# Transformer layer: two gated feed-forward blocks around two sparse attention branches

A Trainium2 kernel in raw Bass, and a series of changes to it. Each change is traced through the code, then its result is given.

`weight_plan` cuts all weights into tiles and each tile into units; the sync engine loads tiles into three `raw` slots, `split_hi` on the scalar engine and `split_lo` on the vector engine write each unit's high and low parts to one of four `whi`/`wlo` slots, and PE's `unit` multiplies them with the activations' high and low parts. In a feed-forward layer `pair` handles one of `FB` = 22 hidden blocks: PE forms the gate and up products in PSUM, the vector engine scales them and multiplies them after the scalar engine's Silu, and the result is stored as `hhi` and `hlo`. The last block has only `FTAIL` = 64 columns; its gate and up columns share one unit, its low part lies in rows 64:128 of `hhi`, and `tail_block` multiplies it in `down_turn`. Counting semaphores such as `raw_in`, `w_hi`, `w_lo`, `unit_done`, `pair_free` and `h_lo` order the engines, with turn offsets inside the `Fori` loops.

## The inputs

The reference program's inputs, by name, type and shape:

~~~text
x_prompt: float32 [1, 256, 1024]
x_sample: float32 [8, 4, 1024]
cache_k_a: float32 [1, 20, 128, 1, 64]
cache_v_a: float32 [1, 20, 128, 1, 64]
cache_kidx_a: float32 [1, 20, 128, 64]
cache_k_b: float32 [1, 20, 128, 2, 64]
cache_v_b: float32 [1, 20, 128, 2, 64]
page_table: int32 [8, 2]
ffn1_norm: float32 [1, 1024]
ffn1_w_in: float32 [1, 1024, 5504]
ffn1_w_out: float32 [1, 2752, 1024]
mix_norm: float32 [1, 1024]
w_in: float32 [1, 1024, 4040]
q_norm_a: float32 [1, 64]
k_norm_a: float32 [1, 64]
q_norm_b: float32 [1, 64]
k_norm_b: float32 [1, 64]
gate_bias: float32 [1, 2048]
w_up_a: float32 [1, 512, 1024]
w_up_b: float32 [1, 512, 1024]
w_out: float32 [1, 1024, 1024]
ffn2_norm: float32 [1, 1024]
ffn2_w_in: float32 [1, 1024, 5504]
ffn2_w_out: float32 [1, 2752, 1024]
~~~

## The kernel

This version passes the check below. Parts that the changes do not touch are left out, as marked.

~~~python
from contextlib import ExitStack
import numpy as np
import concourse.bass as bass
from concourse import mybir
F32 = mybir.dt.float32
F32R = mybir.dt.float32r
BF16 = mybir.dt.bfloat16
I32 = mybir.dt.int32
ALU = mybir.AluOpType
ACT = mybir.ActivationFunctionType
AX = mybir.AxisListType.X
P = 128
EPS = 1e-6
ROPE_THETA = 10000.0
NEG = -float(2.0 ** 100)
TAKEN = -3.0e38
TAKEN_LIMIT = -2.0e38
NP_TOK, N_SEQ, N_NEW = 256, 8, 4
NS_TOK = N_SEQ * N_NEW
N = NP_TOK + NS_TOK
PAST = 256
PAGE = 128
NPG = PAST // PAGE
HD = 64
HEADS = 8
TOPK_PROMPT = NP_TOK // 4
TOPK_SAMPLE = (PAST + N_NEW) // 4
NK_S = PAST + NS_TOK
D = 1024
KB = D // P
DFF = 2752
FB = -(-DFF // P)
FTAIL = DFF - (FB - 1) * P
TC = 256
NR, NU = 3, 4
AHEAD = NU
C_ID, C_SWAP, C_BLK, C_ONE = 0, P, 2 * P, 3 * P
C_COS, C_SIN = 4 * P, 4 * P + N
C_CAUSAL = C_SIN + N
C_MASKS = C_CAUSAL + 2 * P
C_EXP = C_MASKS + NK_S
C_EXPT = C_EXP + 2 * P
C_HSEL = C_EXPT + 2 * NS_TOK
C_ALL = C_HSEL + HEADS
def shape_constants():
# ... lines 46 to 48 left out
    pos = np.concatenate([np.arange(NP_TOK), np.tile(PAST + np.arange(N_NEW), N_SEQ)]).astype(np.float32)
    ang = (pos[None, :] * inv[:, None]).astype(np.float32)
    c[:, C_COS:C_COS + N] = np.tile(np.cos(ang), (4, 1))
    c[:, C_SIN:C_SIN + N] = np.tile(np.concatenate([-np.sin(ang), np.sin(ang)]), (2, 1))
# ... lines 53 to 68 left out
    return c
def weight_plan():
    tiles, units, first = [], [], {}
    def ffn(f):
        first[f"G{f}"] = len(tiles), len(units)
        w = f"ffn{f}_w_in"
        for t in range(FB // 2 - 1):
            n = len(tiles)
            for c0 in (0, DFF):
                tiles.append([(0, P, 0, KB, 0, TC, w, 0, c0 + TC * t)])
            for m in range(2):
                for g in range(2):
                    units.append((n + g, m * P, P, KB))
        n = len(tiles)
        for c0, width in (((FB - 2) * P, P), ((FB - 1) * P, FTAIL)):
            tiles.append([(0, P, 0, KB, 0, 2 * width, w, 0, (c0, c0 + width))])
        for m in range(2):
            for g in range(2):
                units.append((n + g, m * P, P, KB))
        first[f"D{f}"] = len(tiles), len(units)
        w = f"ffn{f}_w_out"
        for c in range(D // TC):
            for k0 in range(0, FB, KB):
                kb = min(KB, FB - k0)
                n = len(tiles)
                full = kb - (k0 + kb == FB)
                tiles.append([(0, P, 0, full, 0, TC, w, k0 * P, c * TC)])
                if full < kb:
                    tiles[-1] += [(s * FTAIL, FTAIL, full, 1, 0, TC, w, (FB - 1) * P, c * TC) for s in range(2)]
                units.extend((n, m * P, P, kb) for m in range(2))
    def one(*cols):
        tiles.append([(0, P, 0, KB, a, w, "w_in", 0, s) for a, w, s in cols])
    ffn(1)
    first["P"] = len(tiles), len(units)
    wqa, wk, wq = 0, HD, HEADS * HD
# ... lines 104 to 120 left out
    one((0, TC, wqa + P))
    one((0, P, wqa + 3 * P), (P, P, ga))
    for g in range(7):
        one((0, TC, ga + P + g * TC))
    one((0, P, ga + 15 * P))
    base = first["P"][0]
    for u in range(33):
        units.append((base + u // 2, (u % 2) * P, HD + HEADS if u == 8 else P, KB))
    first["U"] = len(tiles), len(units)
    for c in range(D // TC):
        n = len(tiles)
        tiles.append([(0, P, 0, 4, 0, TC, "w_up_a", 0, c * TC)]
                     + [(s * HD, HD, 4, 4, 0, TC, "w_up_b", s * 4 * HD, c * TC) for s in range(2)])
        units.extend((n, m * P, P, KB) for m in range(2))
# ... lines 135 to 141 left out
U_QI, U_KA, U_KI, U_KB, U_VB, U_VW, U_QB, U_QA, U_GATE, U_END = 0, 4, 5, 6, 7, 8, 9, 13, 17, 33
NORMED = [U_KA, U_KB] + list(range(U_QB, U_QA + 4))
LAST_QUERY = {U_KB: 0, U_QB + 3: 1, U_QA + 3: 2}
ROTATED = [u for u in range(U_GATE) if u not in (U_VB, U_VW)]
GAIN_OF = {U_KA: 41, U_KB: 43} | {u: 42 for u in range(U_QB, U_QB + 4)} | {u: 40 for u in range(U_QA, U_QA + 4)}
GAIN_ROWS = 44
IDX, MOBA, DSA = 0, 1, 2
N_STEPS = 24
STEPS_OF_SLOT = {12 + i: [2 * i, 2 * i + 1] for i in range(4)} | {u: [u - 9] for u in range(17, U_END)}
KEY_SLOTS = {u: (2 * u - 2, 2 * u - 1) for u in range(1, 7)}
TOK_SLOT = 11
ROT_DELAY = 3
CHORE_SLOT, CHORES_PER_SLOT = 20, 3
def step_kind(m):
    kind, a = divmod(m, 8)
    return (kind, 1, a) if a < 4 else (kind, 0, a - 4) if a < 6 else (kind, 2, a - 6)
def step_heads(form, i):
    return (i // 2, [2 * (i % 2), 2 * (i % 2) + 1], 2 * P) if form == 1 else (i, [0, 1, 2, 3], P)
def out_group(m):
    kind, form, i = step_kind(m)
    g = (kind - 1) * 3 + {1: 0, 0: 1, 2: 2}[form]
    return g, i == {1: 3, 0: 1, 2: 1}[form]
def build(nc, a, o):
# ... lines 165 to 173 left out
    with ctx:
        sems = {}
        def sem(name):
            sems[name] = ctx.enter_context(nc.semaphore(name))
            return sems[name]
        here = [-(-nc.sbuf_base // 128) * 128]
        def sb(name, shape, dt=F32, at=None):
            size = int(np.prod(shape[1:])) * (2 if dt == BF16 else 4)
            where = here[0] if at is None else at
            t = nc.alloc_sbuf_tensor_at(name, shape, dt, offset=where)
            if at is None:
                here[0] += -(-size // 32) * 32
            return t, where
        def new(name, shape, dt=F32):
            return sb(name, shape, dt)[0]
# ... lines 189 to 252 left out
        ps = [ctx.enter_context(nc.psum_tensor(f"ps{i}", [P, 512], F32)) for i in range(8)]
        zloc = ([qi[:, i, :] for i in range(4)] + [kv[:, i, :] for i in range(5)]
                + [qb[:, i, :] for i in range(4)] + [qa[:, i, :] for i in range(4)])
        KT_OF = {IDX: 0, MOBA: 1, DSA: 2}
        Q_OF = {IDX: qi, MOBA: qb, DSA: qa}
        K_OF = {IDX: kv[:, 1, :], MOBA: kv[:, 2, :], DSA: kv[:, 0, :]}
        c_ = lambda at, n, rows_=P: cst[0:rows_, at:at + n]
        raw_in = [sem(f"raw_in{i}") for i in range(NR)]
        tail_in = sem("tail_in")
        up_b_done, a_gated, b_gated, x_rest_in = [sem(s) for s in "up_b_done a_gated b_gated x_rest_in".split()]
        (const_in, consts_in, x_in, rows_in, ptab_in, pages_in, out_done, gains_T, gains_ready, scaled_gains, masks_ready,
         xT_done, x_ready, squares_ready, ms_done, root_ready, rstd_ready, scaled, n_hi, n_lo,
         w_hi, w_lo, unit_done, gate_scaled, up_scaled, silu_done, pair_free, prod_ready, h_hi, h_lo, down_evac, keysT_done, keysT_act, keysT_dve,
         z_ready, zsq_ready, zg_ready, zms_done, zroot_ready, zrstd_ready, zn_ready, swapped, rot_ready, rot_cos, z_final, tok_T, tok_ready, wexp_ps, wexp_ready,
         qz_ready, qz_zero, logits_done, max_done, soft_done, idx_acc, score_ps, score_ready, sel_ready, rinv_ready,
# ... lines 268 to 276 left out
        LOOP_TILES, LOOP_UNITS, LOOP_PAIRS = 6, 12, 6
        G_LOOPS = FB // 2 // 3
        G_HEAD = 2
        D_LOOPS = D // TC // 2
        FIRST_SPLITS = {4: (0,), 7: (1,), 8: (2, 3)}
        MS_AFTER = (2, 1)
        MS_BANK = (7, 0, 7)
        BANKS_FREE = 3
        DOWN_FREE = 3
        TAIL_IN = 33
        UP_A_BANK = (0, 1, 4, 5)
        UP_B_BANK = (7, 6, 2, 3)
        KEYS_BANK = (3, 0)
        def landed_per_turn(n):
            return landed[n + LOOP_TILES] - landed[n]
        def keys_of(g):
            return kt[:, g // 4, :, :].rearrange("p b k -> p (b k)")[:, (g % 4) * 512:(g % 4 + 1) * 512]
        def index_among(u, those):
            return those.index(u)
        def sample_columns(ap, kind, s):
            order = "p (b s m t) -> p s m b t" if kind == MOBA else "p (b m s t) -> p s m b t"
            return ap.rearrange(order, b=N_SEQ, m=4, s=2, t=N_NEW)[:, s]
        def z_bank(u):
            return (6, 7, 1, 2)[u] if u < 4 else 6 + u % 2
        def last_of_bank(u):
            return u - 2 if u >= 6 else u - 4
        def out_views(t, bank, kind, form):
            if form < 2:
                return [(t[:, :, form * P:(form + 1) * P], bank[:, :].rearrange("p (m q) -> p m q", m=4))]
            halves = [slice(s * HD, (s + 1) * HD) for s in range(2)]
            return [(t[h, :, NP_TOK:N].rearrange("p m (b t) -> p m b t", t=N_NEW),
                     sample_columns(bank[h, 0:2 * P], kind, s)) for s, h in enumerate(halves)]
        block = ctx.enter_context(nc.Block())
        @block.sync
        def _(sp):
            def load(n, it=None, turns=1):
                if n >= NR:
                    free = max(tile_split[n - NR + LOOP_TILES * i] - LOOP_UNITS * i for i in range(turns))
                    free = free if it is None else free + LOOP_UNITS * it
                    sp.wait_ge(w_hi, free)
                    sp.wait_ge(w_lo, free)
                for p0, np_, k0, nk, c0, w, name, r0, s0 in tiles[n]:
                    if isinstance(s0, tuple):
                        for g, landed_sem in ((0, raw_in[n % NR]), (1, tail_in)):
                            src = a[name][:, g * DFF + s0[0]:g * DFF + s0[1]].rearrange("(k p) c -> p k c", p=P)
                            sp.dma_start(raw[:, n % NR, :, g * (w // 2):(g + 1) * (w // 2)], src).then_inc(landed_sem, 16)
                        continue
                    src = a[name][r0:r0 + nk * np_, :]
                    if it is None:
                        src = src[:, s0:s0 + w]
                    else:
                        step = tiles[n + LOOP_TILES][0][8] - tiles[n][0][8]
                        src = src[:, bass.ds(it * step + s0, w)]
                    sp.dma_start(raw[p0:p0 + np_, n % NR, k0:k0 + nk, c0:c0 + w],
                                 src.rearrange("(k p) c -> p k c", p=np_)).then_inc(raw_in[n % NR], 16)
            sp.dma_start(xtok[0:NS_TOK, 2, :], a["x_sample"].rearrange("b t d -> (b t) d")).then_inc(x_in, 16)
            for cols, x_part_in in ((slice(0, D // 2), x_in), (slice(D // 2, D), x_rest_in)):
                sp.dma_start(xtok[:, 0:2, cols], a["x_prompt"].rearrange("b (t p) d -> p (b t) d", p=P)[:, :, cols])\
                    .then_inc(x_part_in, 16)
            for f in (1, 2):
                g0, d0 = first[f"G{f}"][0], first[f"D{f}"][0]
                for n in range(LOOP_TILES):
                    load(g0 + n)
                with sp.Fori(0, G_LOOPS - 1) as it:
                    for n in range(LOOP_TILES):
                        load(g0 + LOOP_TILES + n, it, G_LOOPS - 1)
                for n in range(G_LOOPS * LOOP_TILES, 2 * (FB // 2)):
                    load(g0 + n)
                with sp.Fori(0, D_LOOPS) as it:
                    for n in range(LOOP_TILES):
                        load(d0 + n, it, D_LOOPS)
                if f == 1:
                    for n in range(first["P"][0], first["G2"][0]):
                        load(n)
            yp, ys = o["y_prompt"].rearrange("b (t p) d -> p (b t) d", p=P), o["y_sample"].rearrange("b t d -> (b t) d")
            for k0, k1 in ((0, 4), (4, 6), (6, KB)):
                sp.wait_ge(y_ready, k1)
                cols = slice(k0 * P, k1 * P)
                sp.dma_start(yp[:, :, cols], ytok[:, 0:2, cols]).then_inc(out_done, 16)
                sp.dma_start(ys[:, cols], ytok[0:NS_TOK, 2, cols]).then_inc(out_done, 16)
            sp.wait_ge(out_done, 16 * 16)
        @block.gpsimd
        def _(pool):
            pool_ops = [0]
            def squares(r, ready, base):
                n = pool_ops[0]
                for k in range(KB + 1):
                    if k < KB:
                        pool.wait_ge(ready, base + k + 1)
                        if k >= 3:
                            pool.wait_ge(pool_chain, n + 2 * k - 2)
                        dst = sq_block[k % 2] if k else ssq
                        nc.gpsimd.tensor_tensor(dst, x[:, k, :], x[:, k, :], ALU.mult).then_inc(pool_chain, 1)
                    if k >= 2:
                        pool.wait_ge(pool_chain, n + 2 * k - 2)
# ... lines 372 to 374 left out
            squares(0, x_ready, 0)
            nc.gpsimd.dma_start(ptab[:], a["page_table"].rearrange("a b -> (a b)")[None, :]).then_inc(ptab_in, 16)
            pool.wait_ge(ptab_in, 16)
            n_pool = a["cache_k_a"].shape[1]
# ... lines 379 to 393 left out
            def sample_queries(kind):
                if kind == IDX:
                    pool.wait_ge(keysT_done, 12)
                    nc.gpsimd.memset(qz[:], 0.0).then_inc(qz_zero, 1)
                    pool.wait_ge(qz_zero, 1)
                for s in range(2):
                    half = slice(s * HD, (s + 1) * HD)
                    dst = sample_columns(qz[half, kind, :], kind, s)
                    src = Q_OF[kind][half, :, NP_TOK:N].rearrange("p m (b t) -> p m b t", t=N_NEW)
                    nc.gpsimd.tensor_copy(dst, src).then_inc(qz_ready, 1)
                    pool.wait_ge(qz_ready, 2 * kind + s + 1)
            def weigh(m):
                kind, form, i = step_kind(m)
                nh, w = {1: (2, 2 * P), 0: (4, P), 2: (1, NK_S)}[form]
                pool.wait_ge(rinv_ready, m - 7)
                pool.wait_ge(soft_done, m + 1)
                pv = probs[:, m % 2, 0:nh * w].rearrange("p (h k) -> p h k", h=nh)
                r = rinv[:, 4 * m:4 * m + nh].unsqueeze(2).to_broadcast([P, nh, w])
                nc.gpsimd.tensor_tensor(pv, pv, r, ALU.mult).then_inc(probs_ready, 1)
# ... lines 413 to 443 left out
        def _(act):
            act.dma_start(cst[:, 0:P], a["constants"][:, 0:P]).then_inc(const_in, 16)
            act.dma_start(rows[:], a["gain_rows"]).then_inc(rows_in, 16)
            def split_hi(v, it=0):
                n, c0, w, nk = units[v]
                step = 0 if isinstance(it, int) else landed_per_turn(n)
                act.wait_ge(raw_in[n % NR], landed[n] + step * it)
                if v >= NU:
                    act.wait_ge(unit_done, v - NU + 1 + LOOP_UNITS * it)
                nc.scalar.activation(whi[:, v % NU, 0:nk, 0:w], raw[:, n % NR, 0:nk, c0:c0 + w], ACT.Copy)\
                    .then_inc(w_hi, 1)
            preloads = [0]
            def preload(function):
                c = 5 + preloads[0]
                preloads[0] += 1
                nc.scalar.activation(eps_col[:, c:c + 1], eps_col[:, 0:1], function)
            def root(r):
                act.wait_ge(ms_done, r + 1)
                nc.scalar.activation(rms, ps[MS_BANK[r]][:, 0:N], ACT.Sqrt, bias=eps_col[:, 0:1]).then_inc(root_ready, 1)
            def norm_hi(r, k, it=0):
                act.wait_ge(scaled, KB * r + k + 1 + 4 * it)
                at = slice(k, k + 1) if isinstance(it, int) else bass.ds(4 * it + k, 1)
                nc.scalar.activation(nhi[:, at, :], tmp[:, k % 2, :, :], ACT.Copy).then_inc(n_hi, 1)
            for k in range(KB + 1):
                if k < KB:
# ... lines 469 to 474 left out
                if k == 3:
                    act.dma_start(cst[:, P:], a["constants"][:, P:]).then_inc(consts_in, 16)
            act.wait_ge(masks_ready, 1)
            def pair(f, p, it=0):
                v = first[f"G{f}"][1] + 2 * p + 1
                gp = (f - 1) * FB + p
                w = P if p < FB - 1 else FTAIL
                if p == 0:
                    split_hi(v - 1 + AHEAD)
                    split_hi(v + AHEAD)
                    preload(ACT.Sqrt)
                    root(0 if f == 1 else 2)
                    preload(ACT.Silu)
                act.wait_ge(gate_scaled, gp + 1 + LOOP_PAIRS * it)
                nc.scalar.activation(act_tmp[0:w, p % 2, 0, :], act_tmp[0:w, p % 2, 0, :], ACT.Silu).then_inc(silu_done, 1)
                if p:
                    split_hi(v - 1 + AHEAD, it)
                    if p == LOOP_PAIRS:
                        act.wait_ge(tail_in, 32 * (f - 1) + 1 + 32 * it)
                    split_hi(v + AHEAD, it)
                act.wait_ge(prod_ready, gp + 1 + LOOP_PAIRS * it)
                at = slice(p, p + 1) if isinstance(it, int) else bass.ds(LOOP_PAIRS * it + p, 1)
                nc.scalar.activation(hhi[0:w, at, :], tmp[0:w, p % 2, :, :], ACT.Copy).then_inc(h_hi, 1)
            def gate_up(f):
                for p in range(G_HEAD):
                    pair(f, p)
                with act.Fori(0, G_LOOPS) as it:
                    for p in range(G_HEAD, G_HEAD + LOOP_PAIRS):
                        pair(f, p, it)
                for p in range(G_HEAD + G_LOOPS * LOOP_PAIRS, FB):
                    pair(f, p)
            def down_turn(it):
                v0 = first["D1"][1]
                for j in range(LOOP_UNITS):
                    if j % 6 >= 4:
                        norm_hi(1, 2 * (j // 6) + j % 6 - 4, it)
                    split_hi(v0 + j + AHEAD, it)
# ... lines 512 to 548 left out
            def outputs_hi(m):
                if 8 <= m - 2 < N_STEPS and out_group(m - 2)[1]:
                    g = out_group(m - 2)[0]
                    kind, form, _ = step_kind(m - 2)
                    act.wait_ge(pv_done, m - 2 - 8 + 1)
                    dst_t = bhi if kind == MOBA else ahi
                    for dst, src in out_views(dst_t, ps[5 - g % 2], kind, form):
                        ins = nc.scalar.activation(dst, src, ACT.Copy)
                    ins.then_inc(out_hi, 1)
            for u in range(U_END):
# ... lines 559 to 562 left out
                if u == TOK_SLOT:
# ... lines 564 to 568 left out
                    for name, c0, w in (("k_a", 0, 64), ("kidx", 64, 64), ("k_b", 128, 128), ("v_b", 256, 128), ("v_a", 384, 64)):
                        act.dma_start(o[f"new_{name}_p"], tok[:, 0:2, c0:c0 + w]).then_inc(out_done, 16)
                        act.dma_start(o[f"new_{name}_s"], tok[0:NS_TOK, 2, c0:c0 + w]).then_inc(out_done, 16)
                split_hi(vp + u + AHEAD)
                for m in STEPS_OF_SLOT.get(u, []):
# ... lines 574 to 577 left out
                if u - 1 in NORMED:
                    i = index_among(u - 1, NORMED)
                    act.wait_ge(zms_done, i + 1)
                    if i >= 2:
                        act.wait_ge(zn_ready, i - 1)
                    nc.scalar.activation(roots[:, i % 2, :], ps[5][:, 0:N], ACT.Sqrt, bias=eps_col[:, 0:1]).then_inc(zroot_ready, 1)
                    if i == len(NORMED) - 1:
                        preload(ACT.Exp)
                if u in NORMED:
# ... lines 587 to 589 left out
                    if i >= 2:
                        act.wait_ge(zms_done, i - 1)
                    nc.scalar.activation(act_tmp[:, i % 2, 0, :], z, ACT.Square).then_inc(zsq_ready, 1)
                    act.wait_ge(zsq_ready, i + 1)
                    nc.scalar.activation(z, z, ACT.Copy, scale=gains[:, GAIN_OF[u]:GAIN_OF[u] + 1]).then_inc(zg_ready, 1)
# ... lines 595 to 603 left out
            def gate(j):
                for b in (j, 8 + j):
                    act.wait_ge(z_ready, U_GATE + b + 1)
                    nc.scalar.activation(gates[:, b, :], gates[:, b, :], ACT.Sigmoid,
                                         bias=gains[:, 24 + b:25 + b]).then_inc(sig_ready, 1)
# ... lines 609 to 614 left out
            for j in range(8):
                split_hi(vu + j + AHEAD)
                act.wait_ge(m_scaled, j + 1)
                nc.scalar.activation(mhi[:, j, :], tmp[:, j % 2, 0, :], ACT.Copy).then_inc(m_hi, 1)
                if j < 4:
                    gate(j + 4)
# ... lines 621 to 630 left out
        def _(dve):
            chained = [0]
            def link(ins):
                chained[0] += 1
                ins.then_inc(dve_chain, 1)
                dve.wait_ge(dve_chain, chained[0])
            def split_lo(v, it=0):
                n, c0, w, nk = units[v]
                dve.wait_ge(w_hi, v + 1 + LOOP_UNITS * it)
                nc.vector.tensor_tensor(wlo[:, v % NU, 0:nk, 0:w], raw[:, n % NR, 0:nk, c0:c0 + w],
                                        whi[:, v % NU, 0:nk, 0:w].bitcast(F32), ALU.subtract).then_inc(w_lo, 1)
            nc.vector.memset(eps_col[:, 0:1], EPS).then_inc(masks_ready, 1)
            nc.vector.memset(eps_col[:, 1:2], 0.0).then_inc(pair_free, BANKS_FREE)
            nc.vector.memset(eps_col[:, 2:3], 0.0).then_inc(down_evac, DOWN_FREE)
            nc.vector.memset(eps_col[:, 3:4], 0.0).then_inc(tail_in, TAIL_IN)
            dve.wait_ge(gains_T, 1)
            nc.vector.tensor_copy(gains[:], ps[0][:, 0:GAIN_ROWS]).then_inc(gains_ready, 1)
            dve.wait_ge(gains_ready, 1)
            for c in (40, 42):
                nc.vector.tensor_scalar(gains[:, c:c + 1], gains[:, c:c + 1], HD ** -0.5, None, ALU.mult).then_inc(scaled_gains, 1)
            def scale(r, k, ready, base, it=0):
                dve.wait_ge(ready, base + k + 1 + 4 * it)
                if isinstance(it, int):
                    at, g = slice(k, k + 1), slice(8 * r + k, 8 * r + k + 1)
                    if k >= 2:
                        dve.wait_ge(n_lo, KB * r + k - 1)
                else:
                    at, g = bass.ds(4 * it + k, 1), bass.ds(4 * it + 8 * r + k, 1)
                    dve.wait_ge(n_lo, KB * r + k - 1 + 4 * it)
                nc.vector.tensor_scalar(tmp[:, k % 2, :, :], x[:, at, :], gains[:, g], None, ALU.mult).then_inc(scaled, 1)
            def norm_lo(r, k, it=0):
                dve.wait_ge(n_hi, KB * r + k + 1 + 4 * it)
                at = slice(k, k + 1) if isinstance(it, int) else bass.ds(4 * it + k, 1)
                nc.vector.tensor_tensor(nlo[:, at, :], tmp[:, k % 2, :, :], nhi[:, at, :].bitcast(F32),
                                        ALU.subtract).then_inc(n_lo, 1)
            def inverse_rms(r):
                dve.wait_ge(root_ready, r + 1)
                link(nc.vector.reciprocal(rstd[:], rms))
# ... lines 669 to 675 left out
            dve.wait_ge(consts_in, 16)
            nc.vector.tensor_copy(idb[:], c_(C_ID, P)).then_inc(masks_ready, 1)
            nc.vector.tensor_copy(causalb[:], c_(C_CAUSAL, 2 * P)).then_inc(masks_ready, 1)
            def pair(f, p, it=0):
                v = first[f"G{f}"][1] + 2 * p + 1
                gp = (f - 1) * FB + p
                bank, up_bank, w, up = ps[2 * (p % 3)], ps[2 * (p % 3) + 1], P, slice(0, P)
                if p == FB - 1:
                    up_bank, w, up = bank, FTAIL, slice(FTAIL, 2 * FTAIL)
                if p == 0:
                    split_lo(v - 1 + AHEAD)
                    split_lo(v + AHEAD)
                    inverse_rms(0 if f == 1 else 2)
                dve.wait_ge(unit_done, v + 1 + LOOP_UNITS * it if p != FB - 2 else v + 3)
                nc.vector.tensor_tensor(act_tmp[0:w, p % 2, 0, :], bank[0:w, 0:N], rstd[0:w, :],
                                        ALU.mult).then_inc(gate_scaled, 1)
                if gp >= 2:
                    dve.wait_ge(h_lo, gp - 1 + LOOP_PAIRS * it)
                nc.vector.tensor_tensor(tmp[0:w, p % 2, 0, :], up_bank[up, 0:N], rstd[up, :],
                                        ALU.mult).then_inc(pair_free, 1)
                if p:
                    split_lo(v - 1 + AHEAD, it)
                dve.wait_ge(silu_done, gp + 1 + LOOP_PAIRS * it)
                dve.wait_ge(pair_free, gp + 1 + BANKS_FREE + LOOP_PAIRS * it)
                nc.vector.tensor_tensor(tmp[0:w, p % 2, 0, :], act_tmp[0:w, p % 2, 0, :], tmp[0:w, p % 2, 0, :],
                                        ALU.mult).then_inc(prod_ready, 1)
                if p:
                    split_lo(v + AHEAD, it)
                dve.wait_ge(h_hi, gp + 1 + LOOP_PAIRS * it)
                at = slice(p, p + 1) if isinstance(it, int) else bass.ds(LOOP_PAIRS * it + p, 1)
                dst = hlo[:, at, :] if p < FB - 1 else hhi[FTAIL:2 * FTAIL, at, :]
                nc.vector.tensor_tensor(dst, tmp[0:w, p % 2, :, :], hhi[0:w, at, :].bitcast(F32),
                                        ALU.subtract).then_inc(h_lo, 1)
            def gate_up(f):
                for p in range(G_HEAD):
                    pair(f, p)
                with dve.Fori(0, G_LOOPS) as it:
                    for p in range(G_HEAD, G_HEAD + LOOP_PAIRS):
                        pair(f, p, it)
                for p in range(G_HEAD + G_LOOPS * LOOP_PAIRS, FB):
                    pair(f, p)
            def down_turn(f, it, q0=0):
                v0 = first[f"D{f}"][1] + 6 * q0
                for j in range(LOOP_UNITS):
                    q, i = divmod(j, 6)
                    if i >= 4:
                        m = i - 4
                        dve.wait_ge(unit_done, v0 + j + 1 + LOOP_UNITS * it)
                        k = 2 * (q0 + q) + m
                        xk = x[:, k:k + 1, :] if isinstance(it, int) else x[:, bass.ds(4 * it + k, 1), :]
                        bank = ps[(6, 4)[q % 2] + m]
                        nc.vector.scalar_tensor_tensor(xk, bank[:, 0:N].unsqueeze(1), 0.5, xk, ALU.mult, ALU.add)\
                            .then_inc(down_evac, 1)
                        if f == 1:
                            scale(1, k, down_evac, DOWN_FREE, it)
                            norm_lo(1, k, it)
                    if f == 1 and i == 4:
                        continue
                    if f == 1 and i == 5:
                        split_lo(v0 + j - 1 + AHEAD, it)
                    if v0 + j + AHEAD < len(units):
                        split_lo(v0 + j + AHEAD, it)
                    if f == 2 and i == 2 and q0 + q:
                        for k in (2 * (q0 + q) - 2, 2 * (q0 + q) - 1):
                            y_out(k)
# ... lines 741 to 746 left out
            def top_k(work, rounds, final, mask, kind_final):
                r = work.shape[0]
                def one_round(n):
                    link(nc.vector.max(best[0:r, :], work[:]))
                    if n == rounds - 1 and kind_final:
                        link(nc.vector.memset(best[0:r, kind_final:8], TAKEN))
                    link(nc.vector.match_replace(work[:], best[0:r, :], work[:], TAKEN))
                def finish():
                    link(nc.vector.tensor_scalar(work[:], work[:], TAKEN_LIMIT, NEG, ALU.is_gt, ALU.mult))
                    nc.vector.tensor_tensor(final[:], work[:], mask, ALU.add).then_inc(sel_ready, 1)
                return [lambda n=n: one_round(n) for n in range(rounds)] + [finish]
# ... lines 758 to 760 left out
            def attend(m):
                if 8 <= m < N_STEPS:
# ... lines 763 to 765 left out
                    nc.vector.tensor_reduce(nmax[:, 4 * m:4 * m + nh], ps[m % 2][:, 0:nh * w].rearrange("p (h k) -> p h k", h=nh),
                                            AX, ALU.max, negate=True).then_inc(max_done, 1)
                if m == 8:
                    dve.wait_ge(score_ps, 2)
# ... lines 770 to 793 left out
            def outputs_lo(m):
                if 8 <= m - 2 < N_STEPS and out_group(m - 2)[1]:
                    g = out_group(m - 2)[0]
                    kind, form, _ = step_kind(m - 2)
                    dve.wait_ge(out_hi, g + 1)
                    lo_t, hi_t = (blo, bhi) if kind == MOBA else (alo, ahi)
                    for (dst, src), (hi, _) in zip(out_views(lo_t, ps[5 - g % 2], kind, form),
                                                   out_views(hi_t, ps[5 - g % 2], kind, form)):
                        ins = nc.vector.tensor_tensor(dst, src, hi.bitcast(F32), ALU.subtract)
                    ins.then_inc(out_lo, 1)
            for u in range(U_END):
# ... lines 805 to 814 left out
                if u == 0:
                    split_lo(vp + AHEAD)
                    inverse_rms(1)
                dve.wait_ge(unit_done, vp + u + 1)
                bank = ps[z_bank(u)]
                if u < U_GATE:
                    w = units[vp + u][2]
                    nc.vector.tensor_tensor(zloc[u][0:w], bank[0:w, 0:N], rstd[0:w, :], ALU.mult).then_inc(z_ready, 1)
                else:
                    nc.vector.tensor_tensor(gates[:, u - U_GATE, :], bank[:, 0:N], rstd[:], ALU.mult).then_inc(z_ready, 1)
                if u:
                    split_lo(vp + u + AHEAD)
# ... lines 827 to 859 left out
            def merged_lo(j):
                dve.wait_ge(m_hi, j + 1)
                nc.vector.tensor_tensor(mlo[:, j, :], tmp[:, j % 2, 0, :], mhi[:, j, :].bitcast(F32), ALU.subtract).then_inc(m_lo, 1)
            def gate_b(j):
                dve.wait_ge(sig_ready, 2 * j + 2)
                dve.wait_ge(up_b_done, j + 1)
                nc.vector.tensor_tensor(gates[:, 8 + j, :], gates[:, 8 + j, :], ps[UP_B_BANK[j % 4]][:, 0:N],
                                        ALU.mult).then_inc(b_gated, 1)
# ... lines 868 to 872 left out
            for j in range(8):
                dve.wait_ge(unit_done, vu + j + 1)
                nc.vector.tensor_tensor(gates[:, j, :], gates[:, j, :], ps[UP_A_BANK[j % 4]][:, 0:N],
                                        ALU.mult).then_inc(a_gated, 1)
                dve.wait_ge(a_gated, j + 1)
                dve.wait_ge(b_gated, j + 1)
                nc.vector.tensor_tensor(tmp[:, j % 2, 0, :], gates[:, j, :], gates[:, 8 + j, :], ALU.add).then_inc(m_scaled, 1)
                if j < 6:
                    split_lo(vu + j + AHEAD)
# ... lines 882 to 887 left out
            for j in range(8):
                dve.wait_ge(unit_done, vo + j + 1)
                nc.vector.tensor_tensor(x[:, j, :], ps[7 - j % 2][:, 0:N], x[:, j, :], ALU.add).then_inc(o_evac, 1)
                scale(2, j, o_evac, 0)
# ... lines 892 to 897 left out
            def y_out(k):
                dve.wait_ge(yT_done, k + 1)
                bank = ps[k % 2]
                nc.vector.tensor_copy(ytok[:, 0:2, k * P:(k + 1) * P], bank[:, 0:2 * P].rearrange("p (t c) -> p t c", t=2))
                nc.vector.tensor_copy(ytok[0:NS_TOK, 2, k * P:(k + 1) * P], bank[0:NS_TOK, 2 * P:3 * P]).then_inc(y_ready, 1)
            for turn in range(D_LOOPS):
                down_turn(2, 0, 2 * turn)
            for k in range(KB - 2, KB):
                y_out(k)
        @block.tensor
        def _(pe):
            def unit(v, out, xs, it=0, kl=None, start=True, stop=True, wait_x=None, done=None, count=1):
                n, c0, w, nk = units[v]
                pe.wait_ge(w_lo, v + 1 + LOOP_UNITS * it)
                ks = range(nk) if kl is None else kl
                for i, k in enumerate(ks):
                    if wait_x:
                        wait_x(k)
                    hi, lo, r = xs(k)
                    h, l = whi[0:r, v % NU, k, 0:w], wlo[0:r, v % NU, k, 0:w]
                    nc.tensor.matmul(out[0:w, 0:N], h, hi, start=start and i == 0, stop=False)
                    nc.tensor.matmul(out[0:w, 0:N], h, lo, start=False, stop=False)
                    ins = nc.tensor.matmul(out[0:w, 0:N], l, hi, start=False, stop=stop and done is not False and i == len(ks) - 1)
                if done is not False:
                    ins.then_inc(unit_done if done is None else done, count)
            def tail_block(v, out):
                n, _, _, nk = units[v]
                nc.tensor.matmul(out[:, 0:N], whi[:, v % NU, nk - 1, :], hhi[:, FB - 1, :], start=False, stop=False)
                nc.tensor.matmul(out[:, 0:N], wlo[0:FTAIL, v % NU, nk - 1, :], hhi[0:FTAIL, FB - 1, :],
                                 start=False, stop=True).then_inc(unit_done, 1)
            ident = c_(C_ID, P)
            pe.wait_ge(const_in, 16)
            pe.wait_ge(rows_in, 16)
            nc.tensor.transpose(ps[0][:, 0:GAIN_ROWS], rows[:], cst[0:GAIN_ROWS, C_ID:C_ID + GAIN_ROWS]).then_inc(gains_T, 1)
            for k in range(KB):
                if k == 0:
# ... lines 934 to 943 left out
            def mean_square(r):
                if r == 0:
                    pe.wait_ge(consts_in, 16)
                pe.wait_ge(squares_ready, r + 1)
                nc.tensor.matmul(ps[MS_BANK[r]][:, 0:N], c_(C_ONE, P), ssq, start=True, stop=True).then_inc(ms_done, 1)
            normed = lambda k: (nhi[:, k, :], nlo[:, k, :], P)
            def pair(f, p, it=0, r=None):
                v = first[f"G{f}"][1] + 2 * p
                pe.wait_ge(pair_free, (f - 1) * FB + p + 1 + LOOP_PAIRS * it)
                for g in range(2):
                    wait_x = (lambda k: pe.wait_ge(n_lo, KB * r + k + 1)) if r is not None and g == 0 else None
                    unit(v + g, ps[2 * (p % 3) + g], normed, it, wait_x=wait_x)
                    if p < G_HEAD and 2 * p + g == MS_AFTER[f - 1]:
                        mean_square((0, 2)[f - 1])
            def gate_up(f, r):
                for p in range(G_HEAD):
                    pair(f, p, r=r if p == 0 else None)
                with pe.Fori(0, G_LOOPS) as it:
                    for p in range(G_HEAD, G_HEAD + LOOP_PAIRS):
                        pair(f, p, it)
                v = first[f"G{f}"][1] + 2 * (FB - 2)
                for i, (p, g) in enumerate(((FB - 2, 0), (FB - 1, 0), (FB - 2, 1))):
                    if g == 0:
                        pe.wait_ge(pair_free, (f - 1) * FB + p + 1)
                    unit(v + i, ps[2 * (p % 3) + g], normed, count=1 if i < 2 else 2)
            def down_turn(f, it, q0=0, between=None):
                v = first[f"D{f}"][1] + 6 * q0
                for q in range(2):
                    pe.wait_ge(down_evac, KB * (f - 1) + 2 * (q0 + q) + DOWN_FREE - 2 + 4 * it)
                    for t in range(3):
                        pe.wait_ge(h_lo, (f - 1) * FB + min(FB, KB * (t + 1)))
                        for m in range(2):
                            hidden = lambda k, t=t: (hhi[:, KB * t + k, :], hlo[:, KB * t + k, :], P)
                            unit(v + 6 * q + 2 * t + m, ps[(6, 4)[q] + m], hidden, it, start=t == 0, stop=t == 2,
                                 kl=range(KB if t < 2 else FB - 1 - 2 * KB), done=None if t < 2 else False)
                            if t == 2:
                                tail_block(v + 6 * q + 2 * t + m, ps[(6, 4)[q] + m])
                        if between:
                            between(3 * q + t, it)
            def keys_T(g):
                if g == 0:
                    pe.wait_ge(pages_in, 16 * 7 * N_SEQ * NPG)
                if g == 1:
                    pe.wait_ge(root_ready, 2)
                if g >= 2:
                    pe.wait_ge((keysT_act, keysT_dve)[g % 2], g // 2)
                for j in range(4):
                    ins = nc.tensor.transpose(ps[KEYS_BANK[g % 2]][:, j * P:(j + 1) * P], kraw[:, g // 4, (g % 4) * 4 + j, :], ident)
                ins.then_inc(keysT_done, 1)
# ... lines 993 to 1038 left out
            def sample_scores():
                pe.wait_ge(wexp_ready, 2)
                for g in range(2):
                    pe.wait_ge(soft_done, 6 + g + 1)
                    nc.tensor.matmul(ps[3][0:NS_TOK, 0:NK_S], wexp[:, g, :], probs[:, g, 0:NK_S],
                                     start=g == 0, stop=g == 1).then_inc(score_ps, 1)
# ... lines 1045 to 1063 left out
            def outputs(m):
                if 8 <= m < N_STEPS:
# ... lines 1066 to 1072 left out
                    if n == 0:
                        pe.wait_ge(zroot_ready, len(NORMED))
                    if g == 1 and i == 0:
                        pe.wait_ge(rot_ready, len(ROTATED))
                    pT = probsT[:, n % 2, :]
                    if form == 2:
# ... lines 1079 to 1105 left out
            for u in range(U_END):
                for m in STEPS_OF_SLOT.get(u, []):
                    logits(m)
                if u == TOK_SLOT:
                    pe.wait_ge(z_final, index_among(U_KB, ROTATED) + 1)
                    pe.wait_ge(z_ready, U_VW + 1)
                    for t in range(3):
                        r = P if t < 2 else NS_TOK
# ... lines 1114 to 1117 left out
                if u >= 4:
                    pe.wait_ge(z_ready, last_of_bank(u) + 1)
                wait_x = (lambda k: pe.wait_ge(n_lo, KB + k + 1)) if u == 0 else None
                unit(vp + u, ps[z_bank(u)], normed, wait_x=wait_x)
                if u == 0:
                    mean_square(1)
                if u - 1 in NORMED:
                    i = index_among(u - 1, NORMED)
                    pe.wait_ge(zsq_ready, i + 1)
                    if i:
                        pe.wait_ge(zroot_ready, i)
                    nc.tensor.matmul(ps[5][:, 0:N], c_(C_BLK, P), act_tmp[:, i % 2, 0, :], start=True, stop=True).then_inc(zms_done, 1)
                if u - ROT_DELAY in ROTATED:
                    i = index_among(u - ROT_DELAY, ROTATED)
# ... lines 1132 to 1179 left out
            def y_T(k):
                pe.wait_ge(down_evac, DOWN_FREE + KB + k + 1)
                if k >= 2:
                    pe.wait_ge(y_ready, k - 1)
                for t in range(3):
                    r = P if t < 2 else NS_TOK
                    ins = nc.tensor.transpose(ps[k % 2][0:r, t * P:(t + 1) * P], x[:, k, t * P:t * P + r], ident)
                ins.then_inc(yT_done, 1)
            def y_T_before(q):
                for k in (2 * q - 2, 2 * q - 1):
                    y_T(k)
# ... lines 1191 to 1194 left out
INPUTS = ("x_prompt x_sample cache_k_a cache_v_a cache_kidx_a cache_k_b cache_v_b page_table ffn1_w_in "
          "ffn1_w_out w_in w_up_a w_up_b w_out ffn2_w_in ffn2_w_out").split()
WIDE_GAINS = "ffn1_norm mix_norm ffn2_norm gate_bias".split()
HEAD_GAINS = "q_norm_a k_norm_a q_norm_b k_norm_b".split()
LAYER_WEIGHTS = "ffn1_w_in ffn1_w_out w_in w_up_a w_up_b w_out ffn2_w_in ffn2_w_out".split()
def kernel(**inputs):
# ... lines 1201 to 1204 left out
    for name in INPUTS:
        v = np.ascontiguousarray(inputs[name])
        arrays[f"in_{name}"] = v
        a[name] = nc.dram_tensor(f"in_{name}", v.shape, mybir.dt.from_np(v.dtype), kind="ExternalInput").ap()
# ... lines 1209 to 1211 left out
    rows += [np.tile(np.asarray(inputs[n]).reshape(1, HD), (1, 2)) for n in HEAD_GAINS]
    arrays["in_gain_rows"] = np.ascontiguousarray(np.concatenate(rows))
    a["gain_rows"] = nc.dram_tensor("in_gain_rows", (GAIN_ROWS, P), F32, kind="ExternalInput").ap()
    arrays["in_constants"] = shape_constants()
    a["constants"] = nc.dram_tensor("in_constants", (P, C_ALL), F32, kind="ExternalInput").ap()
# ... lines 1217 to 1221 left out
    for name, shape in returned:
        t = nc.dram_tensor(f"out_{name}", shape, F32, kind="ExternalOutput").ap()
# ... lines 1224 to 1232 left out
~~~

## The check

Each version is built for the chip and then run in the instruction-level simulator with its race detector on. The run must end, and the outputs must be finite and agree with the reference within bounds. A version can fail by a data race (a PSUM bank conflict among them), a semaphore race, a deadlock, NaN or inf, wrong values, a read of memory that it has not written, or a refusal by the build. The simulator fills memory that was never written with NaN and refuses most reads of bytes that still belong to an earlier tile.

## Change 1, to the kernel above

~~~diff
--- before.py
+++ after.py
@@ -485,9 +485,12 @@
                     preload(ACT.Sqrt)
                     root(0 if f == 1 else 2)
                     preload(ACT.Silu)
+                if p == FB - 2:
+                    split_hi(v - 1 + AHEAD)
+                    split_hi(v + AHEAD)
                 act.wait_ge(gate_scaled, gp + 1 + LOOP_PAIRS * it)
                 nc.scalar.activation(act_tmp[0:w, p % 2, 0, :], act_tmp[0:w, p % 2, 0, :], ACT.Silu).then_inc(silu_done, 1)
-                if p:
+                if p not in (0, FB - 2):
                     split_hi(v - 1 + AHEAD, it)
                     if p == LOOP_PAIRS:
                         act.wait_ge(tail_in, 32 * (f - 1) + 1 + 32 * it)
@@ -686,6 +689,9 @@
                     split_lo(v - 1 + AHEAD)
                     split_lo(v + AHEAD)
                     inverse_rms(0 if f == 1 else 2)
+                if p == FB - 2:
+                    split_lo(v - 1 + AHEAD)
+                    split_lo(v + AHEAD)
                 dve.wait_ge(unit_done, v + 1 + LOOP_UNITS * it if p != FB - 2 else v + 3)
                 nc.vector.tensor_tensor(act_tmp[0:w, p % 2, 0, :], bank[0:w, 0:N], rstd[0:w, :],
                                         ALU.mult).then_inc(gate_scaled, 1)
@@ -693,13 +699,13 @@
                     dve.wait_ge(h_lo, gp - 1 + LOOP_PAIRS * it)
                 nc.vector.tensor_tensor(tmp[0:w, p % 2, 0, :], up_bank[up, 0:N], rstd[up, :],
                                         ALU.mult).then_inc(pair_free, 1)
-                if p:
+                if p not in (0, FB - 2):
                     split_lo(v - 1 + AHEAD, it)
                 dve.wait_ge(silu_done, gp + 1 + LOOP_PAIRS * it)
                 dve.wait_ge(pair_free, gp + 1 + BANKS_FREE + LOOP_PAIRS * it)
                 nc.vector.tensor_tensor(tmp[0:w, p % 2, 0, :], act_tmp[0:w, p % 2, 0, :], tmp[0:w, p % 2, 0, :],
                                         ALU.mult).then_inc(prod_ready, 1)
-                if p:
+                if p not in (0, FB - 2):
                     split_lo(v + AHEAD, it)
                 dve.wait_ge(h_hi, gp + 1 + LOOP_PAIRS * it)
                 at = slice(p, p + 1) if isinstance(it, int) else bass.ds(LOOP_PAIRS * it + p, 1)
@@ -961,11 +967,8 @@
                 with pe.Fori(0, G_LOOPS) as it:
                     for p in range(G_HEAD, G_HEAD + LOOP_PAIRS):
                         pair(f, p, it)
-                v = first[f"G{f}"][1] + 2 * (FB - 2)
-                for i, (p, g) in enumerate(((FB - 2, 0), (FB - 1, 0), (FB - 2, 1))):
-                    if g == 0:
-                        pe.wait_ge(pair_free, (f - 1) * FB + p + 1)
-                    unit(v + i, ps[2 * (p % 3) + g], normed, count=1 if i < 2 else 2)
+                for p in range(G_HEAD + G_LOOPS * LOOP_PAIRS, FB):
+                    pair(f, p)
             def down_turn(f, it, q0=0, between=None):
                 v = first[f"D{f}"][1] + 6 * q0
                 for q in range(2):
@@ -973,11 +976,10 @@
                     for t in range(3):
                         pe.wait_ge(h_lo, (f - 1) * FB + min(FB, KB * (t + 1)))
                         for m in range(2):
-                            hidden = lambda k, t=t: (hhi[:, KB * t + k, :], hlo[:, KB * t + k, :], P)
-                            unit(v + 6 * q + 2 * t + m, ps[(6, 4)[q] + m], hidden, it, start=t == 0, stop=t == 2,
-                                 kl=range(KB if t < 2 else FB - 1 - 2 * KB), done=None if t < 2 else False)
-                            if t == 2:
-                                tail_block(v + 6 * q + 2 * t + m, ps[(6, 4)[q] + m])
+                            xs = lambda k, t=t: (hhi[0:FTAIL if KB * t + k == FB - 1 else P, KB * t + k, :],
+                                                 hlo[0:FTAIL if KB * t + k == FB - 1 else P, KB * t + k, :],
+                                                 FTAIL if KB * t + k == FB - 1 else P)
+                            unit(v + 6 * q + 2 * t + m, ps[(6, 4)[q] + m], xs, it, start=t == 0, stop=t == 2)
                         if between:
                             between(3 * q + t, it)
             def keys_T(g):
~~~

The change has PE run the last two gate/up blocks through `pair`, moves the splits of pair `FB - 2` earlier on both engines, and has `down_turn` take the tail block as an ordinary block of `FTAIL` rows. Two things are to be checked: whether each bank that the vector engine's `pair` reads holds the unit it expects, and whether `hlo[0:FTAIL, FB - 1, :]` is written before `down_turn` reads it.

For `f = 1`, `weight_plan` makes units 40 to 43 gate 20, the packed gate 21 and up 21, up 20, and an unfilled column range. PE's `pair` puts 40 and 41 into `ps[4]` and `ps[5]`, then 42 and 43 into `ps[0]` and `ps[1]`. The vector engine's `pair` still takes up 20 from `ps[5]` and both tail products from the two halves of `ps[0]`. Four increments bring `unit_done` to 44, so its waits pass and it multiplies the wrong units.

For `p = 21` the line `dst = hlo[:, at, :] if p < FB - 1 else hhi[FTAIL:2 * FTAIL, at, :]` chooses `hhi`, and that write raises `h_lo` to 22. In `down_turn` at `t == 2` PE waits for `h_lo` >= 22. `unit` then runs `k` from 0 to 5, and at `k = 5` the block is 21, so `lo` is `hlo[0:64, 21, :]`.

The count came from a write to another buffer, so PE reads part of `hlo` that was never written. This read lies in the first layer, before any output exists to be compared, so it is met before the wrong banks matter.

Verdict: it reads memory that it has not written, or goes out of bounds.

Result: the version read memory that it had not written, or went out of bounds.

~~~text
RuntimeError: Attempt to read data for sbuf tensor hlo_56 (id: 13) accessed memory that's uninitialized
~~~

## Change 2, to the kernel above

~~~diff
--- before.py
+++ after.py
@@ -691,7 +691,7 @@
                                         ALU.mult).then_inc(gate_scaled, 1)
                 if gp >= 2:
                     dve.wait_ge(h_lo, gp - 1 + LOOP_PAIRS * it)
-                nc.vector.tensor_tensor(tmp[0:w, p % 2, 0, :], up_bank[up, 0:N], rstd[up, :],
+                nc.vector.tensor_tensor(tmp[0:w, p % 2, 0, :], ps[2 * (p % 3) + 1][0:w, 0:N], rstd[0:w, :],
                                         ALU.mult).then_inc(pair_free, 1)
                 if p:
                     split_lo(v - 1 + AHEAD, it)
@@ -703,8 +703,7 @@
                     split_lo(v + AHEAD, it)
                 dve.wait_ge(h_hi, gp + 1 + LOOP_PAIRS * it)
                 at = slice(p, p + 1) if isinstance(it, int) else bass.ds(LOOP_PAIRS * it + p, 1)
-                dst = hlo[:, at, :] if p < FB - 1 else hhi[FTAIL:2 * FTAIL, at, :]
-                nc.vector.tensor_tensor(dst, tmp[0:w, p % 2, :, :], hhi[0:w, at, :].bitcast(F32),
+                nc.vector.tensor_tensor(hlo[0:w, at, :], tmp[0:w, p % 2, :, :], hhi[0:w, at, :].bitcast(F32),
                                         ALU.subtract).then_inc(h_lo, 1)
             def gate_up(f):
                 for p in range(G_HEAD):
~~~

The change makes the vector engine's `pair` read every up product from rows `0:w` of the odd bank and write every low part to `hlo[0:w, at, :]`, the tail block included. Two things are to be checked: whether the tail's up product lies in `ps[2 * (p % 3) + 1][0:w, 0:N]`, and whether all rows of `hhi[:, FB - 1, :]` that `tail_block` reads have been written.

For `f = 1`, PE's `gate_up` sends unit 41, the packed tail, to `ps[2 * (21 % 3)]`, which is `ps[0]`: gate 21 in rows 0:64 and up 21 in rows 64:128. Unit 42 goes to `ps[5]`. Bank `ps[1]` last received unit 37, up block 18, in pair 18. At `p = 21` the new operand `ps[2 * (p % 3) + 1][0:w, 0:N]` is therefore 64 rows of up block 18: written and finite, but the wrong factor.

For block 21 the scalar engine's `pair` writes `hhi[0:w, at, :]` with `w` = 64. The vector engine's `pair` now writes `hlo[0:64, 21, :]`, so these two writes leave rows 64:128 of `hhi[:, 21, :]` unfilled. PE passes `h_lo` >= 22, which counts pairs whichever buffer they wrote.

`tail_block` then multiplies `whi[:, v % NU, nk - 1, :]` by `hhi[:, FB - 1, :]`, all 128 rows, and half of that operand is memory never written. The read comes in the first layer's `down_turn`, before outputs exist, so it is met ahead of the wrong up product.

Verdict: it reads memory that it has not written, or goes out of bounds.

Result: the version read memory that it had not written, or went out of bounds.

~~~text
RuntimeError: Attempt to read data for sbuf tensor hhi_55 (id: 12) accessed memory that's partially uninitialized
~~~

## Change 3, to the kernel above

~~~diff
--- before.py
+++ after.py
@@ -485,9 +485,12 @@
                     preload(ACT.Sqrt)
                     root(0 if f == 1 else 2)
                     preload(ACT.Silu)
+                if p == FB - 2:
+                    split_hi(v - 1 + AHEAD)
+                    split_hi(v + AHEAD)
                 act.wait_ge(gate_scaled, gp + 1 + LOOP_PAIRS * it)
                 nc.scalar.activation(act_tmp[0:w, p % 2, 0, :], act_tmp[0:w, p % 2, 0, :], ACT.Silu).then_inc(silu_done, 1)
-                if p:
+                if p not in (0, FB - 2):
                     split_hi(v - 1 + AHEAD, it)
                     if p == LOOP_PAIRS:
                         act.wait_ge(tail_in, 32 * (f - 1) + 1 + 32 * it)
@@ -686,6 +689,9 @@
                     split_lo(v - 1 + AHEAD)
                     split_lo(v + AHEAD)
                     inverse_rms(0 if f == 1 else 2)
+                if p == FB - 2:
+                    split_lo(v - 1 + AHEAD)
+                    split_lo(v + AHEAD)
                 dve.wait_ge(unit_done, v + 1 + LOOP_UNITS * it if p != FB - 2 else v + 3)
                 nc.vector.tensor_tensor(act_tmp[0:w, p % 2, 0, :], bank[0:w, 0:N], rstd[0:w, :],
                                         ALU.mult).then_inc(gate_scaled, 1)
@@ -693,13 +699,13 @@
                     dve.wait_ge(h_lo, gp - 1 + LOOP_PAIRS * it)
                 nc.vector.tensor_tensor(tmp[0:w, p % 2, 0, :], up_bank[up, 0:N], rstd[up, :],
                                         ALU.mult).then_inc(pair_free, 1)
-                if p:
+                if p not in (0, FB - 2):
                     split_lo(v - 1 + AHEAD, it)
                 dve.wait_ge(silu_done, gp + 1 + LOOP_PAIRS * it)
                 dve.wait_ge(pair_free, gp + 1 + BANKS_FREE + LOOP_PAIRS * it)
                 nc.vector.tensor_tensor(tmp[0:w, p % 2, 0, :], act_tmp[0:w, p % 2, 0, :], tmp[0:w, p % 2, 0, :],
                                         ALU.mult).then_inc(prod_ready, 1)
-                if p:
+                if p not in (0, FB - 2):
                     split_lo(v + AHEAD, it)
                 dve.wait_ge(h_hi, gp + 1 + LOOP_PAIRS * it)
                 at = slice(p, p + 1) if isinstance(it, int) else bass.ds(LOOP_PAIRS * it + p, 1)
~~~

The change moves the two weight splits of pair `FB - 2` to the start of `pair`, on both the scalar and the vector engine, leaving the matmuls as they are. Two things are to be checked: whether the `unit_done`, `w_hi` and `raw_in` waits of the moved splits can all be met at that point, and whether the `whi` and `wlo` slots they overwrite are no longer being read by PE.

For `f = 1`, pair 20 has `v` = 41, so the moved splits are units 44 and 45, and `split_hi` waits for `unit_done` 41 and 42. PE issues units 40, 41 and 42, which raise it to 41, 42 and 44. They need `pair_free` 21 and 22, reached with the preset 3 by pairs 0 to 18, and `w_lo` 41 to 43, raised in pairs 18 and 19. Both splits read tile 22, which replaces tile 19; that tile's last unit, 39, is split in pair 17. The vector engine's `w_hi` 45 and 46 come from splits that the scalar engine issues before its `gate_scaled` wait. Nothing here needs pair 20's later work.

Units 44 and 45 take slots 0 and 1, last used by units 40 and 41. Each increment sits on a unit's last matmul, and the Trainium skill ("TensorE: Matmul & The Clock Gate") states that matmuls complete in program order, so PE has left both `whi` slots. `wlo` follows through `w_hi`. Slots 2 and 3 stay untouched, and `if p not in (0, FB - 2):` prevents a second split.

Verdict: it passes the check.

Result: the version passed the check.
